# A change to a kernel

A Trainium2 kernel in raw Bass. Each change is traced through the code before it is run; then its result is given, and at the end why.

## The inputs

From the reference program:

~~~python
D_MODEL = 1024
BATCH = 1
SEQ = 256
DEPTH = 1
HG_HEADS = 4
HG_DK = 128
HG_DV = 128
HG_KEY_WIDTH = HG_HEADS * HG_DK
HG_WIDTH = HG_HEADS * HG_DV
HG_CHUNK = 64
MB_HEADS = 8
MB_DH = 64
MB_WIDTH = MB_HEADS * MB_DH
MB_BLOCK = 256
MB_TOPK = 3
MB_QCHUNK = 16
REL_BUCKETS = 32
REL_MAX_DIST = 128
N_GROUPS = 4
EXPERTS_PER_GROUP = 8
N_EXPERTS = N_GROUPS * EXPERTS_PER_GROUP
TOP_K = 2
EXPERT_HIDDEN = 512
MOE_BLOCK = 128
DN_ALPHA = (2.0 * DEPTH) ** 0.25
DN_BETA = (8.0 * DEPTH) ** -0.25
NORM_EPS = 1e-5
IN_SIZES = (HG_KEY_WIDTH, HG_KEY_WIDTH, HG_WIDTH, HG_WIDTH, MB_WIDTH, MB_WIDTH, MB_WIDTH, D_MODEL, D_MODEL)
IN_COLS = sum(IN_SIZES)
DEPTH_2 = 2
FOX_HEADS = 8
FOX_HEAD_DIM = 64
DIFF_HEADS = 4
DIFF_HEAD_DIM = 64
DIFF_V_DIM = 2 * DIFF_HEAD_DIM
FOX_WIDTH = FOX_HEADS * FOX_HEAD_DIM
DIFF_WIDTH = DIFF_HEADS * DIFF_V_DIM
MIX_WIDTH = FOX_WIDTH + DIFF_WIDTH
D_FF = 2816
Q_BLOCK = 128
ROPE_THETA = 10000.0
FFN_RES_WEIGHT = 0.5
IN_COLS_2 = int(sum(IN_SPLITS))
def setup_inputs(seed=0):
    out = dict(first_inputs(seed))
    for name, value in second_inputs(seed + 1).items():
        if name != "x":
            out[name + "_2"] = value
    return out
def setup_inputs(seed=0):
    import zlib
    import numpy as np
    out = dict(_drawn_inputs(seed))
    spreads = {}
    factors = {'lb_logits': 3.875,
     'hg_norm_g': 2.798,
     'rel_bias': 3.114,
     'b_group': 4.058,
     'b_expert': 4.35,
     'ffn1_norm_2': 4.287,
     'lambda_q1_2': 4.528,
     'diff_subln_2': 17.005,
     'ffn2_norm_2': 5.815,
     'final_norm_2': 7.493,
     'mix_norm_2': 2.973,
     'lambda_q2_2': 3.714,
     'lambda_k2_2': 3.305}
    for name, (base, spread) in spreads.items():
        noise = np.random.default_rng([zlib.crc32(name.encode()), seed]).standard_normal(out[name].shape)
        drawn = base * np.exp(spread * noise) if base else spread * noise
        out[name] = __import__('jax').numpy.asarray(drawn.astype(out[name].dtype))
    for name, factor in factors.items():
        out[name] = (out[name] * factor).astype(out[name].dtype)
    return out
~~~

## The kernel

This version passes the check below. Parts that the changes do not touch are left out, as marked.

~~~python
import math
from contextlib import ExitStack
import numpy as np
import concourse.bass as bass
from concourse import mybir
F32 = mybir.dt.float32
F32R = mybir.dt.float32r
I32 = mybir.dt.int32
ALU = mybir.AluOpType
ACT = mybir.ActivationFunctionType
AX = mybir.AxisListType
P = 128
T = 256
TT = T // P
D = 1024
KB = D // P
HG_HEADS = 4
SUB = 16
NSUB = T // SUB
MB_HEADS = 8
DH = 64
BUCKETS = 32
# ... lines 23 to 28 left out
LAYERS = 2
D_FF = 2816
CHUNKS = D_FF // P
EPS = 1e-5
ALPHA = 2.0 ** 0.25
NEG = -1e30
PER_SLOT = 24
SLOT = PER_SLOT * P
RING = 8
PLACES = (6, 7, 0, 1, 5)
HI_BUFS = 3
PART_A = 16
FIRST_RAW = 4
VCOLS = 256
V_SLOTS = 4
T_BLOCKS = 36
FIRST_SLOTS = 16 + 6
EXPERT_SLOTS = 4
MOE_SLOTS = EXPERTS * EXPERT_SLOTS
WIN = 32
PAIRED = 8
MIX_ORDER = ("d0", "d1", "v2", "d2", "d3", "f0", "f1", "v3", "f2", "f3", "v0", "v1")
WITH_FORGET = MIX_ORDER.index("v2")
FORGET_BANKS = (6, 7)
HEADS_AT = ("d0", "d1", "d2", "d3", "f0", "f1", "f2", "f3")
# ... lines 54 to 62 stand in the diff
ASSIGNED = T * TOP_K
ROUTER_AT = 8 * P
FIRST_UNITS = 22
LAYER_UNITS = len(MIX_ORDER)
LOCAL = T
SEEN = (slice(0, P), slice(P, 3 * P))
# ... lines 69 to 77 left out
    at, out = 0, {}
# ... lines 79 to 82 left out
PAIRS = KB // 2
# ... lines 84 to 87 left out
FIRST_V_UNIT = 9
# ... lines 89 to 109 left out
THIRDS = 3
FIRST_UNREAD = 8
THIRD = SLOT // THIRDS
FIRST_SPLIT = FIRST_SLOTS + 2 * (THIRDS - 1)
# ... lines 114 to 116 left out
        self.eng, self.sem, self.n = eng, sem, 0
# ... lines 118 to 131 left out
def program(nc, x_in, first_w, moe_w, layer_w, consts_in, late_in, iota_in, params_in, rows_in, b_v_in, out):
    ctx = ExitStack()
    with ctx:
        def sb(name, shape, dt=F32):
            return ctx.enter_context(nc.sbuf_tensor(name, shape, dt))
        def overlaid(name, shape, before, parts, after):
            with nc.sbuf_tensor(name, shape, F32) as first:
                pass
            if before:
                sb(f"{name}_before", [P, before])
            later = [sb(part, [P, *s], F32R) for part, s in parts.items()]
            if after:
                sb(f"{name}_after", [P, after])
            return first, *later
        sems = {}
        def S(name):
            if name not in sems:
                sems[name] = ctx.enter_context(nc.semaphore(name))
            return sems[name]
# ... lines 151 to 158 left out
        ring, lo_first, w_hi, lo_last = overlaid("ring", [P, RING, SLOT], 0, {
            "lo_first": (2, SLOT), "w_hi": (HI_BUFS, SLOT), "lo_last": (3, SLOT)}, 0)
        x_t = sb("x_t", [P, KB, T])
# ... lines 162 to 170 stand in the diff
        negb_tile = sb("negb", [P, 12])
# ... lines 172 to 177 left out
        band = sb("band", [P, 8, SUB])
        decays = sb("decays", [P, 2, 4 * NSUB])
# ... lines 180 to 190 stand in the diff
                n = math.prod(shape)
                v = area[:, at:at + n]
# ... lines 193 to 203 left out
        mq, mk, grow, bias = one["mq"], one["mk"], one["grow"], one["bias"]
# ... lines 205 to 210 left out
        bias_row = probs_t[0:8, 0, :, :].rearrange("p a t -> p (a t)")
# ... lines 212 to 225 left out
        counts_t = probs[0:EXPERTS, 2, :, :].rearrange("p a t -> p (a t)")
        three = carve({"qk": (16, T), "od": (4, T), "ncum": (T,), "ffn": (4, T),
# ... lines 228 to 239 stand in the diff
            return one["gates"][:, b, :] if b < 8 else one["gates_mid"][:, b - 8, :] if b < 12 else f_hg[:, b - 12, :]
# ... lines 241 to 279 left out
        def param(name, i, n=1, parts=P):
            at = p_at[name][0] + i
            return params[0:parts, at:at + n]
# ... lines 283 to 288 left out
        def norm_gain(value, b):
            if value > 3 * LAYERS:
                return param("final", b)
            return gain((value - 1) // 3, ("ffn1", "mix", "ffn2")[(value - 1) % 3], b)
        def lam_init(layer, i):
            at = c_at["lam_init"][0] + 2 * layer + i
            return consts[:, at:at + 1]
# ... lines 296 to 332 stand in the diff
        layer_full = [S(f"layer_full{i}") for i in range(len(PLACES))]
        moe_full = ring_full + [layer_full[i] for i in AREA_FULL]
# ... lines 335 to 341 left out
        ones, ident = const("ones"), const("ident")
        seen = probs[:, :, :, :].rearrange("p u j t -> p u (j t)")[:, :, 0:3 * P]
        seen_t = probs_t[:, :, :, :].rearrange("p u j t -> p u (j t)")[:, :, 0:3 * P]
        block = ctx.enter_context(nc.Block())
        @block.sync
        def _(sp):
# ... lines 348 to 396 left out
            for q in range(LAYERS * LAYER_SLOTS):
                at = q % len(PLACES)
                if q == len(PLACES) - 1:
# ... lines 400 to 406 stand in the diff
                    sp.wait_ge(S("qk_read"), PAIRED * layer + i + 1)
                    for b in range(P // 32):
                        to, of = slice(32 * b, 32 * b + 32), slice(32 * (b ^ 1), 32 * (b ^ 1) + 32)
                        sp.dma_start(partner[to, pair, :], qk[of, pair, :]).then_inc(partner_landed[i % 2], 16)
# ... lines 411 to 414 left out
            sp.wait_ge(S("stored"), 16 * PAIRS)
        @block.gpsimd
        def _(pool):
            own = Chain(pool, S("pool_own"))
# ... lines 419 to 432 stand in the diff
                    for unit in range(2 * (n % 2), 2 * (n % 2) + 2):
# ... lines 434 to 456 left out
            def front_folded(n):
                pool.wait_ge(S("x_updates"), PAIRS * (n - 1) + 2)
                pool.tensor_tensor(h_t[:, 0:2, :], x_t[:, 0:2, :], x_t[:, 2:4, :], ALU.add)\
                    .then_inc(S("x_by_pool"), 1)
# ... lines 461 to 469 stand in the diff
            pool.wait_ge(S("x_updates"), 3)
            own(pool.tensor_tensor(h_t[:, 0:2, :], h_t[:, 0:2, :], x_t[:, 4:6, :], ALU.add))
            pool.tensor_tensor(h_t[:, 0, :], h_t[:, 0, :], h_t[:, 1, :], ALU.add).then_inc(S("x_by_pool"), 1)
            pool.wait_ge(S("wide_done"), PAIRS)
# ... lines 474 to 500 left out
        def _(pe):
            def half(bank, i, parts=P):
                return ps[bank][0:parts, i * T:(i + 1) * T]
            def spread_factor(bank, n):
                pe.wait_ge(S("factor_ready"), n + 1)
                for j in range(TT):
                    m = pe.matmul(ps[bank][:, T + j * P:T + (j + 1) * P], r_tok[:, j:j + 1].to_broadcast([P, P]), ident,
                                  start=True, stop=True)
                m.then_inc(S("factor_spread"), 1)
# ... lines 510 to 907 left out
            combine(False, "wide_done")
# ... lines 909 to 915 stand in the diff
            def block_ready(value, k):
                pe.wait_ge(S("h_ready"), FIRST_H + KB * (value - 1) + k + 1)
            def swiglu(layer, f):
# ... lines 919 to 957 stand in the diff
                def evacuated(name):
                    if name[0] == "v":
                        pe.wait_ge(S("v_read"), V_SLOTS * (layer + 1) + VALUES_AT.index(name) + 1)
                    else:
                        pe.wait_ge(S("qk_read"), PAIRED * layer + HEADS_AT.index(name) + 1)
                def project(u):
                    q, bank = at + u, PROJECT_BANKS[u]
# ... lines 965 to 970 stand in the diff
                            block_ready(value, k)
                        if u == 1 and part == 1 and k == 0:
                            norm_sum(value)
                        first = part == k == 0 if u == 0 else k == 0
# ... lines 975 to 1139 left out
            for p in range(PAIRS):
# ... lines 1141 to 1150 stand in the diff
            def root(name, value, out_ap, in_ap, told):
# ... lines 1152 to 1339 left out
            with act.Fori(0, EXPERTS) as e:
# ... lines 1341 to 1343 left out
                with act.Fori(0, passes) as w:
# ... lines 1345 to 1355 left out
                    act.copy(y, ps[3][:, 0:T].rearrange("p (s n) -> p s n", s=2)).then_inc(S("y_ready"), 1)
            act.copy(lbs[:, 0:1], lbs[:, 4:5]).then_inc(S("moe_done"), 1)
            def hi_a(q):
                if q >= LAYERS * LAYER_SLOTS:
# ... lines 1360 to 1386 stand in the diff
            def table_for_root():
                act.activation(lbs[:, 1:2], lbs[:, 4:5], ACT.Sqrt)
# ... lines 1389 to 1399 stand in the diff
                    act.wait_ge(S("var_ready"), 4)
                    act.activation(stat[:, 0, :], stat[:, 1, :], ACT.Sqrt, bias=bias_mean, scale=1.0 / D)\
                        .then_inc(S("std_ready"), 1)
# ... lines 1403 to 1417 stand in the diff
                    m = act.activation(x_t[:, k, :], x_t[:, k, :], ACT.Identity, scale=param("ln2_g", k),
                                       bias=param("ln2_b", k))
                m.then_inc(S("x_updates"), 1)
            def mixer(layer):
# ... lines 1422 to 1428 stand in the diff
                        src = ps[FORGET_BANKS[j]][:, 0:VCOLS] if u == WITH_FORGET else \
# ... lines 1430 to 1448 left out
                def diff_squares(i):
                    act.wait_ge(S("pair_out"), PAIRED * layer + 2 * i + 2)
                    act.activation(sq[:, 2 * i:2 * i + 2, :], od[:, 2 * i:2 * i + 2, :], ACT.Square)\
# ... lines 1452 to 1459 stand in the diff
                hi_a(at + 4)
# ... lines 1461 to 1517 left out
            for k in range(KB):
                act.wait_ge(S("scaled"), 4 + k + 1)
                act.activation(h_hi[:, k, :], h_t[:, k, :], ACT.Identity, bias=first_bias[:, k:k + 1])\
                    .then_inc(S("h_hi_ready"), 1)
            for layer in range(LAYERS):
                swiglu(layer, 0)
# ... lines 1524 to 1532 stand in the diff
            own = Chain(dve, S("dve_own"))
            tt, ts, stt = dve.tensor_tensor, dve.tensor_scalar, dve.scalar_tensor_tensor
# ... lines 1535 to 1561 left out
            def split_lo(n):
                if n < 2:
                    for i in range(THIRDS):
                        dve.wait_ge(S("hi_a_ready"), first_split(n, i))
                        cols = slice(THIRD * i, THIRD * (i + 1))
                        tt(first_lo(n)[:, cols], first_raw(n)[:, cols], first_hi(n)[:, cols].bitcast(F32), ALU.subtract)\
                            .then_inc(S("lo_a_ready"), 1)
                    return
                dve.wait_ge(S("hi_a_ready"), first_split(n))
                cols = slice(0, first_width(n))
# ... lines 1572 to 1578 stand in the diff
                else:
                    m = stt(xb, pb, by, xb, ALU.mult, ALU.add)
                m.then_inc(S("x_updates"), 1)
# ... lines 1582 to 1584 left out
            def updated(value, of, by, banks=(4, 5, 6, 7)):
                update(of, 0, 1.0, by, banks)
                update(of, 1, 1.0, by, banks)
                tokens_lo(value, 0)
                tokens_lo(value, 1)
                update(of, 2, 1.0, by, banks)
                tokens_lo(value, 2)
                tokens_lo(value, 3)
# ... lines 1593 to 1601 stand in the diff
                dve.wait_ge(S("sq_folded"), 2 * value - 2)
                own(tt(sq[:, 0:2, :], sq[:, 0:2, :], sq[:, 4:6, :], ALU.add))
                tt(sq[:, 0, :], sq[:, 0, :], sq[:, 1, :], ALU.add).then_inc(S("sq_summed"), 1)
            def tokens_lo(value, k):
                dve.wait_ge(S("h_hi_ready"), FIRST_H + KB * (value - 1) + k + 1)
                if value == 1:
                    stt(h_lo[:, k, :], h_t[:, k, :], first_bias[:, k:k + 1], h_hi[:, k, :].bitcast(F32),
                        ALU.add, ALU.subtract).then_inc(S("h_ready"), 1)
                    return
                stt(h_lo[:, k, :], x_t[:, k, :], norm_gain(value, k), h_hi[:, k, :].bitcast(F32),
                    ALU.mult, ALU.subtract).then_inc(S("h_ready"), 1)
            def lo_a(q, cols=None):
                if q >= LAYERS * LAYER_SLOTS:
                    return
                cols = cols or a_part(q)
                dve.wait_ge(S("hi_a_ready"), FIRST_SPLIT + q + 1)
                m = tt(lo_of(q)[:, cols], ring[:, PLACES[q % len(PLACES)], cols], hi_of(q)[:, cols].bitcast(F32),
                       ALU.subtract)
# ... lines 1620 to 1628 stand in the diff
                dve.wait_ge(S("std_ready"), n + 1)
                dve.reciprocal(r_tok[:], r_tok[:]).then_inc(S("factor_ready"), 1)
                dve.wait_ge(S("factor_spread"), min(n, 3) + 1)
            def half_of(bank):
                return ps[bank][:, 0:T]
            def second_norm():
# ... lines 1635 to 1643 left out
                for i in range(2):
                    dve.wait_ge(S("sq_ready"), PAIRS + 2 * i + 2)
                    a, b = sq[:, 4 * i:4 * i + 2, :], sq[:, 4 * i + 2:4 * i + 4, :]
                    tt(h_t[:, 4 + 2 * i:6 + 2 * i, :], a, b, ALU.add).then_inc(S("folded"), 1)
                lo_a(0, slice(D, PART_A * P))
                dve.wait_ge(S("sum_ready"), 4)
# ... lines 1650 to 1656 stand in the diff
                        .then_inc(S("scaled"), 1)
                    if k >= 2:
                        tokens_lo(1, k - 2)
# ... lines 1660 to 1673 stand in the diff
                pair = x_t[:, 2 * p:2 * p + 2, :]
                tt(pair, pair, over(stat[:, 2, :], 2), ALU.mult).then_inc(S("scaled"), 1)
# ... lines 1676 to 1734 left out
            mask = const("band").rearrange("p (d t) -> p d t", d=SUB)
# ... lines 1736 to 1743 stand in the diff
# ... lines 1744 to 1811 left out
# ... lines 1812 to 1818 stand in the diff
# ... lines 1819 to 2011 left out
# ... lines 2012 to 2042 stand in the diff
                def evacuate(u):
                    dve.wait_ge(S("a_used"), sum(n % LAYER_SLOTS != FFN2_AT - 1 for n in range(at + u + 1)))
# ... lines 2045 to 2182 left out
                lo_a(at + 17)
# ... lines 2184 to 2200 stand in the diff
    t = np.arange(T)
    bucket = np.arange(T, dtype=np.int64)
    half = BUCKETS // 2
# ... lines 2204 to 2209 left out
    band = (np.arange(SUB)[None, None, :] == (idx % SUB)[:, None, None] + np.arange(SUB)[None, :, None])
# ... lines 2211 to 2232 left out
def sub_blocks(w):
    k, n = w.shape
    return w.reshape(k // P, P, n // P, P).transpose(1, 2, 0, 3)
def flat(*parts):
    return np.concatenate([p.reshape(P, -1) for p in parts], axis=1)
def slots(a, n):
    full = np.zeros((P, n * SLOT), np.float32)
    full[:, :a.shape[1]] = a
    return full.reshape(P, n, SLOT).transpose(1, 0, 2)
# ... lines 2242 to 2244 left out
        part = w[:, v * VCOLS:(v + 1) * VCOLS].reshape(KB, P, VCOLS).transpose(1, 0, 2)
# ... lines 2246 to 2249 left out
FORGET = slice(3 * MB_HEADS * DH, 3 * MB_HEADS * DH + 8)
def layouts(i):
    w, b = i["w_in"][0], i["b_in"][0]
    at = {}
    first = 0
    for name, n in (("q", 512), ("f", 512), ("v", 512), ("g", 512), ("mq", 512), ("mk", 512), ("mv", 512),
                    ("ga", 1024), ("gb", 1024)):
        at[name] = slice(first, first + n)
# ... lines 2258 to 2267 left out
    for e in range(EXPERTS):
        up = i["w_gate_up"][0, e].reshape(KB, P, 2, GROUP, P).transpose(1, 0, 3, 2, 4)
        down = i["w_down"][0, e].reshape(4, P, D).transpose(1, 0, 2)
        moe_w[4 * e:4 * e + 4] = slots(flat(up, down), 4)
    layer_w = np.empty((LAYERS * LAYER_SLOTS, P, SLOT), np.float32)
    for n in range(LAYERS):
# ... lines 2274 to 2282 stand in the diff
        heads = {"d": (sub_blocks(dq), sub_blocks(dk)), "f": (sub_blocks(fq), sub_blocks(fk))}
# ... lines 2284 to 2327 left out
~~~

## The check

Each version is built for the chip and then run in the instruction-level simulator with its race detector on. The run must end, and the outputs must be finite and agree with the reference within bounds. A version can fail by a data race, a semaphore race, a deadlock, NaN or inf, wrong values, a read of memory that it has not written, or a refusal by the build. The simulator fills memory that was never written with NaN and refuses most reads of bytes that still belong to an earlier tile.

## Change 1, to the kernel above

~~~diff
--- before.py
+++ after.py
@@ -54,9 +54,11 @@
 VALUES_AT = ("v2", "v3", "v0", "v1")
 PARTNERS_AFTER = {1: (0, 1), 3: (2,), 4: (3,)}
 MIX_SLOTS = len(MIX_ORDER) + 4
-MIX_AT = CHUNKS
+GU_SLOTS = -(-CHUNKS * 2 * KB // PER_SLOT)
+FFN_SLOTS = GU_SLOTS + KB
+MIX_AT = FFN_SLOTS
 FFN2_AT = MIX_AT + MIX_SLOTS
-LAYER_SLOTS = FFN2_AT + CHUNKS
+LAYER_SLOTS = FFN2_AT + FFN_SLOTS
 LAYER_AT = FIRST_SLOTS + MOE_SLOTS
 WINDOWS = T // WIN
 GROUP = P // WIN
@@ -162,9 +164,9 @@
         h_t = sb("h_t", [P, KB, T])
         sq = sb("sq", [P, KB, T])
         stat = sb("stat", [P, 4, T])
-        vtok = sb("vtok", [P, TT, D])
-        probs = sb("probs", [P, 4, TT, T])
-        probs_t = sb("probs_t", [P, 2, TT, T])
+        vtok, hid_vtok = overlaid("vtok", [P, TT, D], 0, {"hid_vtok": (4, 2, T)}, 0)
+        probs, hid_probs = overlaid("probs", [P, 4, TT, T], 0, {"hid_probs": (4, 2, T)}, 0)
+        probs_t, hid_probs_t = overlaid("probs_t", [P, 2, TT, T], 0, {"hid_probs_t": (2, 2, T)}, 0)
         small = sb("small", [P, 4, 4, TT])
         meta = sb("meta", [1, 2 * EXPERTS], I32)
         lbs = sb("lbs", [P, 24])
@@ -180,11 +182,12 @@
         r_tok = sb("r_tok", [P, TT])
         AREA = 13824
         SPLIT = 2 * (KB + 3) * T
-        area, hi_front, _, lo_front, hi_back, lo_back, _, h_hi, h_lo, hid_hi, hid_lo = overlaid(
+        area, hi_front, skip_front, lo_front, hi_back, lo_back, _, h_split, hid_own = overlaid(
             "area", [P, AREA], 0,
             {"hi_front": (4, T), "skip_front": (8, T), "lo_front": (4, T), "hi_back": (4, T), "lo_back": (4, T),
              "skip_back": (AREA - SPLIT - 24 * T,),
-             "h_hi": (KB, T), "h_lo": (KB, T), "hid_hi": (3, T), "hid_lo": (3, T)}, 0)
+             "h_split": (2, KB, T), "hid_own": (3, 2, T)}, 0)
+        h_hi, h_lo = h_split[:, 0], h_split[:, 1]
         def carve(sizes, limit=AREA):
             at, got = 0, {}
             for name, shape in sizes.items():
@@ -228,12 +231,13 @@
                        "late": (late_n,)}, AREA - SPLIT)
         qk, od, ncum = three["qk"], three["od"], three["ncum"]
         partner = h_t
-        gated, hidden = three["ffn"][:, 0:2, :], three["ffn"][:, 2:4, :]
+        gate_pair = three["ffn"].rearrange("p (n s) t -> p n s t", n=2)
         pair_t = (probs_t[:, :, :, :].rearrange("p u j t -> p u (j t)"),
                   three["ffn"].rearrange("p (u j) t -> p u (j t)", u=2))
         scratch = nc.dram_tensor("bias_rows_dram", [8, 2 * T], F32, kind="Internal").ap()
         copies = nc.dram_tensor("bias_copies_dram", [P, MB_HEADS * 2 * T], F32, kind="Internal").ap()
-        ps = [ctx.enter_context(nc.psum_tensor(f"bank{i}", [P, 512], F32)) for i in range(8)]
+        bank = ctx.enter_context(nc.psum_tensor("bank", [P, 8, 512], F32))
+        ps = [bank[:, i, :] for i in range(8)]
         ring_full = [S(f"ring_full{i}") for i in range(RING)]
         partner_landed = [S("even_partner_landed"), S("odd_partner_landed")]
         def gate_rows(b):
@@ -296,37 +300,74 @@
         def halves(bank):
             return ps[bank][:, :].rearrange("p (a t) -> p a t", a=2)
         MIXED_BANKS = (2, 3, 1, 0)
-        GATE_BANKS = ((0, 1, 2, 3), MIXED_BANKS)
+        GATE_BANKS = (4, 6, 0, 2)
+        FIRST_GATE_BANKS = (2, 0, 4, 6)
+        DOWN_BANKS = (0, 2, 4, 6)
+        FIRST_DOWN_BANKS = (4, 6, 0, 2)
         PROJECT_BANKS = (0, 1, 6, 0, 1, 0, 1, 0, 1, 0, 1, 0)
         def is_ffn(q):
             return not MIX_AT <= q % LAYER_SLOTS < FFN2_AT
-        def ends_update(q):
-            return q % LAYER_SLOTS in (CHUNKS - 1, FFN2_AT - 1, LAYER_SLOTS - 1)
-        def update_of(q):
-            return 3 + 3 * (q // LAYER_SLOTS) + (CHUNKS - 1, FFN2_AT - 1, LAYER_SLOTS - 1).index(q % LAYER_SLOTS)
-        def ffn_slots(q):
-            return sum(is_ffn(n) for n in range(q + 1))
+        def has_b(q):
+            n = q % LAYER_SLOTS
+            return is_ffn(q) and (n if n < MIX_AT else n - FFN2_AT) < GU_SLOTS - 1
+        def b_parts(q):
+            return sum(has_b(n) for n in range(q + 1))
+        def wide_before(value):
+            return PAIRS * (2 if value > 2 else value - 1) + PAIRS * sum(v % 3 == 1 for v in range(4, value))
         def a_part_used(eng, q):
             if q % LAYER_SLOTS == FFN2_AT - 1:
-                eng.wait_ge(S("wide_done"), PAIRS * update_of(q))
+                eng.wait_ge(S("wide_done"), wide_before(4 + 3 * (q // LAYER_SLOTS)) + PAIRS)
             else:
                 eng.wait_ge(S("a_used"), sum(n % LAYER_SLOTS != FFN2_AT - 1 for n in range(q + 1)))
         def slot_consumed(eng, q):
-            if not is_ffn(q):
+            if has_b(q):
+                eng.wait_ge(S("b_used"), b_parts(q))
+            else:
                 a_part_used(eng, q)
-            elif ends_update(q):
-                eng.wait_ge(S("wide_done"), PAIRS * update_of(q))
+        def gate_up_place(at, c, side, k):
+            slot, block = divmod(2 * KB * c + KB * side + k, PER_SLOT)
+            return at + slot, block * P
+        def chunk_done(eng, at, c):
+            q = at + c // 3 * 2 + (c % 3 > 0)
+            if c % 3 == 2:
+                eng.wait_ge(S("b_used"), b_parts(q))
             else:
-                eng.wait_ge(S("b_used"), sum(is_ffn(n) and not ends_update(n) for n in range(q + 1)))
+                a_part_used(eng, q)
+        def parts_of(at, c):
+            q = at + c // 3 * 2
+            return ((q, "a"),) if c % 3 == 0 else ((q, "b"), (q + 1, "a")) if c % 3 == 1 else ((q + 1, "b"),)
+        def hid_split(c):
+            at = 2 * c
+            for part in (hi_front, skip_front, lo_front, hi_back):
+                if at < part.shape[1]:
+                    return part[:, at:at + 2, :]
+                at -= part.shape[1]
+            if c < 14:
+                return hid_vtok[:, c - 10, :, :]
+            if c < 18:
+                return hid_probs[:, c - 14, :, :]
+            if c < 20:
+                return hid_probs_t[:, c - 18, :, :]
+            return hid_own[:, c - 20, :, :]
+        def slot_width(q):
+            n = q % LAYER_SLOTS
+            if is_ffn(q):
+                n = n if n < MIX_AT else n - FFN2_AT
+                return SLOT if n < GU_SLOTS - 1 else PART_A * P if n == GU_SLOTS - 1 else CHUNKS * P
+            return KB * (VCOLS + 8) if n == MIX_AT + WITH_FORGET else PART_A * P
+        def norm_bank(value):
+            return 4 if value % 3 == 2 else 2
         def lo_of(q):
             place = PLACES[q % len(PLACES)]
             return lo_first[:, place, :] if place < 2 else lo_last[:, place - 5, :]
         def hi_of(q):
             return w_hi[:, q % HI_BUFS, :]
-        part_a, part_b = slice(0, PART_A * P), slice(PART_A * P, SLOT)
-        values_forget = slice(0, KB * (VCOLS + 8))
         def a_part(q):
-            return values_forget if q % LAYER_SLOTS == MIX_AT + WITH_FORGET else part_a
+            n = q % LAYER_SLOTS
+            odd = has_b(q) and (n if n < MIX_AT else n - FFN2_AT) % 2
+            return slice(0, KB * P if odd else PART_A * P if has_b(q) else slot_width(q))
+        def b_part(q):
+            return slice(a_part(q).stop, SLOT)
         EXPERT_SLOT_USED = ("expert_slot0_used", "expert_slot1_used", "expert_slot2_used", "down_done")
         def settled(eng):
             eng.sem_inc(S("waits_passed"), 1)
@@ -400,7 +441,8 @@
                     sp.wait_ge(S("moe_done"), 1)
                 elif q >= len(PLACES):
                     slot_consumed(sp, q - len(PLACES))
-                sp.dma_start(ring[:, PLACES[at], :], layer_w[q]).then_inc(layer_full[at], 16)
+                cols = slice(0, slot_width(q))
+                sp.dma_start(ring[:, PLACES[at], cols], layer_w[q][:, cols]).then_inc(layer_full[at], 16)
                 layer, n = divmod(q - len(PLACES), LAYER_SLOTS)
                 for i in PARTNERS_AFTER.get(n - MIX_AT, ()):
                     pair = slice(2 * i, 2 * i + 2)
@@ -419,14 +461,14 @@
             pool.memset(h_t[:], 0.0).then_inc(S("band_p_zero"), 1)
             own(pool.memset(bias_row[:, T:2 * T], NEG))
             pool.wait_ge(S("bias_row_ready"), 1)
-            pool.dma_start(scratch, bias_row).then_inc(S("bias_stored"), 16)
-            pool.wait_ge(S("bias_stored"), 16)
+            pool.dma_start(scratch, bias_row).then_inc(S("bias_moved"), 16)
+            pool.wait_ge(S("bias_moved"), 16)
             rows_of = MB_HEADS * 2 * T
             pool.dma_start(copies, bass.AP(tensor=scratch.tensor, offset=0, ap=[[0, P], [1, rows_of]]))\
-                .then_inc(S("bias_copied"), 16)
-            pool.wait_ge(S("bias_copied"), 16)
+                .then_inc(S("bias_moved"), 16)
+            pool.wait_ge(S("bias_moved"), 2 * 16)
             src = bass.AP(tensor=copies.tensor, offset=P - 1, ap=[[rows_of - 1, P], [2 * T, MB_HEADS], [1, LOCAL]])
-            pool.dma_start(bias, src).then_inc(S("bias_loaded"), 16)
+            pool.dma_start(bias, src).then_inc(S("bias_moved"), 16)
             def attention():
                 for n in range(MB_HEADS // 2):
                     pool.wait_ge(S("recip_ready"), n + 1)
@@ -461,9 +503,9 @@
             def scaled(layer, f):
                 for c in range(CHUNKS):
                     n = CHUNKS * (2 * layer + f) + c
-                    pool.wait_ge(S("silu_done"), n + 1)
-                    sg = gated[:, n % 2, :]
-                    pool.tensor_tensor(sg, sg, stat[:, 3, :], ALU.mult).then_inc(S("silu_scaled"), 1)
+                    pool.wait_ge(S("gate_scaled"), n + 1)
+                    up = gate_pair[:, n % 2, 1, :]
+                    pool.tensor_tensor(up, up, stat[:, 3, :], ALU.mult).then_inc(S("up_scaled"), 1)
             attention()
             pool.wait_ge(S("x_updates"), 2)
             own(pool.tensor_tensor(h_t[:, 0:2, :], x_t[:, 0:2, :], x_t[:, 2:4, :], ALU.add))
@@ -909,7 +951,7 @@
             second_norm_sums()
             def norm_sum(value):
                 pe.wait_ge(S("sq_summed"), value - 1)
-                pe.matmul(half(4, 0), ones, sq[:, 0, :], start=True, stop=True).then_inc(S("sum_ready"), 1)
+                pe.matmul(half(norm_bank(value), 0), ones, sq[:, 0, :], start=True, stop=True).then_inc(S("sum_ready"), 1)
             def weight_product(out_ap, q, at, b_hi, b_lo, start, stop, **flags):
                 return product(out_ap, hi_of(q)[:, at:at + P], lo_of(q)[:, at:at + P], b_hi, b_lo,
                                start, stop, **flags)
@@ -919,39 +961,55 @@
                 at = LAYER_SLOTS * layer + FFN2_AT * f
                 first_chunk = CHUNKS * (2 * layer + f)
                 value = 3 * layer + 1 + 2 * f
+                gate_banks, down_banks = (FIRST_GATE_BANKS, FIRST_DOWN_BANKS) if value == 1 else (GATE_BANKS, DOWN_BANKS)
                 def gate_up(c):
-                    q, bank = at + c, GATE_BANKS[f][c % 4]
-                    pe.wait_ge(S("lo_a_ready"), FIRST_SPLIT + q + 1)
+                    first_bank = gate_banks[c % 4]
                     if c >= 4:
-                        pe.wait_ge(S("hid_made"), first_chunk + c - 3)
+                        pe.wait_ge(S("halves_summed"), first_chunk + c - 3)
+                    elif value > 1 and first_bank == norm_bank(value):
+                        pe.wait_ge(S("var_ready"), 3 + value)
+                    elif value == 1 and first_bank == 4:
+                        pe.wait_ge(S("var_ready"), 4)
+                    if c == 0 and layer and not f:
+                        block_ready(value, 5)
                     order = [(side, k) for side in range(2) for k in range(KB)]
                     for side, k in sorted(order, key=lambda n: n[1]) if c == 0 else order:
+                        q, at_block = gate_up_place(at, c, side, k)
+                        if k == 0 and (c % 3 == 1 or side == 0):
+                            if c % 3 == 2 or c % 3 == 1 and side == 0:
+                                pe.wait_ge(S("lo_b_ready"), b_parts(q))
+                            else:
+                                pe.wait_ge(S("lo_a_ready"), FIRST_SPLIT + q + 1)
                         if c == 0 and side == 0:
                             block_ready(value, k)
                         if value > 1 and c == 1 and side == 1 and k == 0:
                             norm_sum(value)
-                        m = weight_product(half(bank, side), q, (side * KB + k) * P, h_hi[:, k, :], h_lo[:, k, :],
-                                           start=side == k == 0, stop=k == KB - 1, skip_group_check=True)
+                        cols = slice(at_block, at_block + P)
+                        pe.matmul(halves(first_bank + side), hi_of(q)[:, cols], h_split[:, :, k, :],
+                                  start=k == 0, stop=False, skip_group_check=True)
+                        m = pe.matmul(half(first_bank + side, 0), lo_of(q)[:, cols], h_hi[:, k, :],
+                                      start=False, stop=k == KB - 1, skip_group_check=True)
+                        if c % 3 == 1 and side == 0 and k == KB - 1:
+                            m.then_inc(S("b_used"), 1)
+                    m.then_inc(S("b_used" if c % 3 == 2 else "a_used"), 1)
+                def down(j):
+                    q, to = at + GU_SLOTS + j, down_banks[j // 2] + j % 2
+                    pe.wait_ge(S("lo_a_ready"), FIRST_SPLIT + q + 1)
+                    last_in = max(c for c in range(CHUNKS) if gate_banks[c % 4] == down_banks[j // 2])
+                    pe.wait_ge(S("halves_summed"), first_chunk + last_in + 1)
+                    for c in range(CHUNKS):
+                        if j == 0:
+                            pe.wait_ge(S("hid_made"), first_chunk + c + 1)
+                        cols = slice(c * P, (c + 1) * P)
+                        pe.matmul(halves(to), hi_of(q)[:, cols], hid_split(c), start=c == 0, stop=False,
+                                  skip_group_check=True)
+                        m = pe.matmul(half(to, 0), lo_of(q)[:, cols], hid_split(c)[:, 0, :], start=False,
+                                      stop=c == CHUNKS - 1, skip_group_check=True)
                     m.then_inc(S("a_used"), 1)
-                def down(c):
-                    q, n = at + c, first_chunk + c
-                    pe.wait_ge(S("lo_b_ready"), ffn_slots(q))
-                    pe.wait_ge(S("hid_made"), n + 1)
-                    for j in range(KB):
-                        m = weight_product(half(4 + j // 2, j % 2), q, (2 * KB + j) * P, hid_hi[:, n % 3, :],
-                                           hid_lo[:, n % 3, :], start=c == 0 and j % 2 == 0, stop=c == CHUNKS - 1,
-                                           skip_group_check=True)
-                        if c == CHUNKS - 1 and j % 2:
-                            m.then_inc(S("wide_done"), 1)
-                    if c < CHUNKS - 1:
-                        m.then_inc(S("b_used"), 1)
-                gate_up(0)
-                gate_up(1)
-                for c in range(2, CHUNKS):
+                for c in range(CHUNKS):
                     gate_up(c)
-                    down(c - 2)
-                down(CHUNKS - 2)
-                down(CHUNKS - 1)
+                for j in range(KB):
+                    down(j)
             def mixer(layer):
                 at = LAYER_SLOTS * layer + MIX_AT
                 value = 3 * layer + 2
@@ -965,6 +1023,8 @@
                     pe.wait_ge(S("lo_a_ready"), FIRST_SPLIT + q + 1)
                     if bank in PROJECT_BANKS[:u]:
                         evacuated(MIX_ORDER[max(n for n in range(u) if PROJECT_BANKS[n] == bank)])
+                    if u == 0:
+                        block_ready(value, 5)
                     order = [(part, k) for part in range(2) for k in range(KB)]
                     for part, k in sorted(order, key=lambda n: n[1]) if u == 0 else order:
                         if u == 0 and part == 0:
@@ -1141,10 +1201,10 @@
                 pe.wait_ge(S("sq_ready"), PAIRS * (1 + 3 * LAYERS) + p + 1)
                 for k in (2 * p, 2 * p + 1):
                     for j in range(TT):
-                        last = pe.matmul(ps[4][:, j:j + 1], sq[:, k, j * P:(j + 1) * P], ones[:, 0:1],
+                        last = pe.matmul(ps[0][:, j:j + 1], sq[:, k, j * P:(j + 1) * P], ones[:, 0:1],
                                          start=k == j == 0, stop=k == KB - 1, skip_group_check=True)
             last.then_inc(S("sum_ready"), 1)
-            spread_factor(4, 3)
+            spread_factor(0, 3)
         @block.scalar
         def _(act):
             own = Chain(act, S("act_own"))
@@ -1360,27 +1420,34 @@
                     return
                 act.wait_ge(layer_full[q % len(PLACES)], 16 * (LAYER_FULL[q % len(PLACES)] + q // len(PLACES) + 1))
                 if q >= HI_BUFS:
-                    a_part_used(act, q - HI_BUFS)
+                    slot_consumed(act, q - HI_BUFS)
                 cols = a_part(q)
                 act.copy(hi_of(q)[:, cols], ring[:, PLACES[q % len(PLACES)], cols]).then_inc(S("hi_a_ready"), 1)
             def hi_b(q):
-                if q >= HI_BUFS and is_ffn(q - HI_BUFS):
-                    slot_consumed(act, q - HI_BUFS)
-                act.copy(hi_of(q)[:, part_b], ring[:, PLACES[q % len(PLACES)], part_b]).then_inc(S("hi_b_ready"), 1)
+                if has_b(q) and q < LAYERS * LAYER_SLOTS:
+                    cols = b_part(q)
+                    act.copy(hi_of(q)[:, cols], ring[:, PLACES[q % len(PLACES)], cols]).then_inc(S("hi_b_ready"), 1)
+            def hi_parts(at, c):
+                for q, part in parts_of(at, c):
+                    if part == "a":
+                        hi_a(q)
+                    else:
+                        hi_b(q)
             def square(p):
                 pair = slice(2 * p, 2 * p + 2)
                 act.activation(sq[:, pair, :], x_t[:, pair, :], ACT.Square).then_inc(S("sq_ready"), 1)
-            def tokens_hi(value, q_before):
+            def pair_hi(value, p):
+                act.wait_ge(S("x_updates"), PAIRS * (1 + value) + p + 1)
+                for k in (2 * p, 2 * p + 1):
+                    act.activation(h_hi[:, k, :], x_t[:, k, :], ACT.Copy, scale=norm_gain(value, k))\
+                        .then_inc(S("h_hi_ready"), 1)
+                square(p)
+            def mixed_tokens_hi(value, q_before):
                 for p in range(PAIRS):
                     act.wait_ge(S("x_updates"), PAIRS * (1 + value) + p + 1)
-                    if p == 0 and q_before % LAYER_SLOTS != FFN2_AT - 1:
-                        a_part_used(act, q_before)
                     if p == PAIRS - 1:
                         a_part_used(act, q_before)
-                    for k in (2 * p, 2 * p + 1):
-                        act.activation(h_hi[:, k, :], x_t[:, k, :], ACT.Copy, scale=norm_gain(value, k))\
-                            .then_inc(S("h_hi_ready"), 1)
-                    square(p)
+                    pair_hi(value, p)
             def norm_root(value, function):
                 root("var_ready", 3 + value, stat[:, 0, :], stat[:, 1, :], "std_ready")
                 act.activation(lbs[:, 1:2], lbs[:, 4:5], function)
@@ -1389,11 +1456,21 @@
             def swiglu(layer, f):
                 at = LAYER_SLOTS * layer + FFN2_AT * f
                 value = 3 * layer + 1 + 2 * f
-                if at:
-                    tokens_hi(value, at - 1)
+                def copy_halves(c):
+                    n = CHUNKS * (2 * layer + f) + c
+                    first_bank = (GATE_BANKS if at else FIRST_GATE_BANKS)[c % 4]
+                    chunk_done(act, at, c)
+                    if n >= 2:
+                        act.wait_ge(S("hid_made"), n - 1)
+                    act.copy(gate_pair[:, n % 2], bank[:, first_bank:first_bank + 2, T:2 * T])\
+                        .then_inc(S("halves_copied"), 1)
+                if f:
+                    mixed_tokens_hi(value, at - 1)
                     table_for_root()
+                if f or not at:
+                    hi_b(at)
+                    hi_b(at + 1)
                 hi_a(at + 2)
-                hi_b(at)
                 if at:
                     norm_root(value, ACT.Silu)
                 else:
@@ -1403,15 +1480,30 @@
                     act.activation(lbs[:, 1:2], lbs[:, 4:5], ACT.Silu)
                 for c in range(CHUNKS):
                     n = CHUNKS * (2 * layer + f) + c
+                    copy_halves(c)
                     act.wait_ge(S("gate_scaled"), n + 1)
-                    sg = gated[:, n % 2, :]
+                    sg = gate_pair[:, n % 2, 0, :]
                     act.activation(sg, sg, ACT.Silu).then_inc(S("silu_done"), 1)
-                    if c:
-                        hi_a(at + c + 2)
-                    if c < CHUNKS - 1:
-                        hi_b(at + c + 1)
+                    if c + 4 < CHUNKS:
+                        hi_parts(at, c + 4)
+                    elif c != CHUNKS - 3:
+                        hi_a(at + GU_SLOTS + (0, 0, 1, 2)[c + 4 - CHUNKS])
                     if not at and RESIDUAL_AT <= c < RESIDUAL_AT + PAIRS:
                         second_norm_made(c - RESIDUAL_AT)
+                if value < 3 * LAYERS:
+                    table_for_root()
+                for j in range(KB):
+                    if j < KB - 1:
+                        hi_a(at + GU_SLOTS + 3 + j)
+                        if f and j >= KB - 3:
+                            hi_b(at + GU_SLOTS + 3 + j)
+                    if j % 2:
+                        p = j // 2
+                        if value < 3 * LAYERS:
+                            pair_hi(value + 1, p)
+                        else:
+                            act.wait_ge(S("x_updates"), PAIRS * (2 + 3 * LAYERS) + p + 1)
+                            square(p)
             def second_norm_made(p):
                 act.wait_ge(S("scaled"), 4 + KB + p + 1)
                 for k in (2 * p, 2 * p + 1):
@@ -1422,7 +1514,7 @@
                 at = LAYER_SLOTS * layer + MIX_AT
                 value = 3 * layer + 2
                 def evacuate(u):
-                    slot_at = sum(is_ffn(n) or n % LAYER_SLOTS != FFN2_AT - 1 for n in range(at + u + 1))
+                    slot_at = sum(n % LAYER_SLOTS != FFN2_AT - 1 for n in range(at + u + 1))
                     act.wait_ge(S("a_used"), slot_at)
                     i = int(MIX_ORDER[u][1])
                     for j in range(TT):
@@ -1452,8 +1544,6 @@
                         .then_inc(S("od_sq_ready"), 1)
                 def mixed_hi(lo, hi):
                     act.copy(h_hi[:, lo:hi, :], h_t[:, lo:hi, :]).then_inc(S("mix_hi_ready"), 1)
-                tokens_hi(value, at - 1)
-                table_for_root()
                 hi_a(at + 2)
                 norm_root(value, ACT.Exp)
                 hi_a(at + 3)
@@ -1524,9 +1614,6 @@
                 mixer(layer)
                 swiglu(layer, 1)
             table_for_root()
-            for p in range(PAIRS):
-                act.wait_ge(S("x_updates"), PAIRS * (2 + 3 * LAYERS) + p + 1)
-                square(p)
             root("var_ready", 4 + 3 * LAYERS, r_tok[:], r_tok[:], "std_ready")
         @block.vector
         def _(dve):
@@ -1572,7 +1659,7 @@
                 tt(first_lo(n)[:, cols], first_raw(n)[:, cols], first_hi(n)[:, cols].bitcast(F32), ALU.subtract)\
                     .then_inc(S("lo_a_ready"), 1)
             def update(value, p, x_by, by, banks=(4, 5, 6, 7)):
-                dve.wait_ge(S("wide_done"), PAIRS * (value - 1) + p + 1)
+                dve.wait_ge(S("wide_done"), wide_before(value) + p + 1)
                 xb, pb = x_t[:, 2 * p:2 * p + 2, :], halves(banks[p])
                 if by == 1.0:
                     m = stt(xb, xb, x_by, pb, ALU.mult, ALU.add)
@@ -1593,9 +1680,16 @@
                 update(of, 3, 1.0, by, banks)
                 for k in range(4, KB):
                     tokens_lo(value, k)
+            def ffn_update(value, at, p):
+                a_part_used(dve, at + GU_SLOTS + 2 * p + 1)
+                first_bank = (DOWN_BANKS if at else FIRST_DOWN_BANKS)[p]
+                xb = x_t[:, 2 * p:2 * p + 2, :]
+                own(stt(xb, bank[:, first_bank:first_bank + 2, 0:T], 0.5, xb, ALU.mult, ALU.add))
+                stt(xb, bank[:, first_bank:first_bank + 2, T:2 * T], 0.5, xb, ALU.mult, ALU.add)\
+                    .then_inc(S("x_updates"), 1)
             def rms_factor(value):
                 dve.wait_ge(S("sum_ready"), 4 + value)
-                ts(stat[:, 1, :], ps[4][:, 0:T], 1.0 / D, EPS, ALU.mult, ALU.add).then_inc(S("var_ready"), 1)
+                ts(stat[:, 1, :], half_of(norm_bank(value)), 1.0 / D, EPS, ALU.mult, ALU.add).then_inc(S("var_ready"), 1)
                 dve.wait_ge(S("std_ready"), 3 + value)
                 return dve.reciprocal(stat[:, 3, :], stat[:, 0, :])
             def squares_summed(value):
@@ -1620,9 +1714,17 @@
                 if cols.stop == a_part(q).stop:
                     m.then_inc(S("lo_a_ready"), 1)
             def lo_b(q):
-                dve.wait_ge(S("hi_b_ready"), ffn_slots(q))
-                tt(lo_of(q)[:, part_b], ring[:, PLACES[q % len(PLACES)], part_b], hi_of(q)[:, part_b].bitcast(F32),
-                   ALU.subtract).then_inc(S("lo_b_ready"), 1)
+                if has_b(q) and q < LAYERS * LAYER_SLOTS:
+                    cols = b_part(q)
+                    dve.wait_ge(S("hi_b_ready"), b_parts(q))
+                    tt(lo_of(q)[:, cols], ring[:, PLACES[q % len(PLACES)], cols], hi_of(q)[:, cols].bitcast(F32),
+                       ALU.subtract).then_inc(S("lo_b_ready"), 1)
+            def lo_parts(at, c):
+                for q, part in parts_of(at, c):
+                    if part == "a":
+                        lo_a(q)
+                    else:
+                        lo_b(q)
             def factor_of_tokens(bank, sums, n):
                 dve.wait_ge(S("sum_ready"), sums)
                 ts(r_tok[:], ps[bank][:, 0:TT], 1.0 / D, EPS, ALU.mult, ALU.add).then_inc(S("var_ready"), 1)
@@ -1650,7 +1752,7 @@
                 ts(r_tok[:], ps[1][:, 0:TT], 1.0 / D, EPS, ALU.mult, ALU.add).then_inc(S("var_ready"), 1)
                 dve.wait_ge(S("std_ready"), 3)
                 dve.reciprocal(r_tok[:], r_tok[:]).then_inc(S("factor_ready"), 1)
-                lo_a(1, slice(0, D))
+                lo_a(1)
                 dve.wait_ge(S("factor_spread"), 3)
                 for k in range(KB):
                     stt(h_t[:, k, :], x_t[:, k, :], gain_first[:, k:k + 1], ps[1][:, T:2 * T], ALU.mult, ALU.mult)\
@@ -1660,14 +1762,14 @@
                 own.mark(dve.tensor_copy(stat[:, 2, :], ps[1][:, T:2 * T]))
                 tokens_lo(1, KB - 2)
                 tokens_lo(1, KB - 1)
-                lo_a(1, slice(D, PART_A * P))
+                lo_b(0)
             def first_factor():
                 dve.wait_ge(S("sum_ready"), 5)
                 own(ts(bias_mean, ps[6][:, 0:1], 1.0 / D, EPS, ALU.mult, ALU.add))
                 own(tt(stat[:, 1, :], stat[:, 2, :], half_of(4), ALU.mult))
                 own(stt(stat[:, 1, :], half_of(5), 2.0, stat[:, 1, :], ALU.mult, ALU.add))
                 tt(stat[:, 1, :], stat[:, 1, :], stat[:, 2, :], ALU.mult).then_inc(S("var_ready"), 1)
-                lo_a(2)
+                lo_b(1)
                 dve.wait_ge(S("std_ready"), 4)
                 own(dve.reciprocal(stat[:, 3, :], stat[:, 0, :]))
             def residual_scaled(p):
@@ -1736,8 +1838,7 @@
             def band_spread():
                 dve.wait_ge(S("band_turned"), 1)
                 turned = ps[4][:, 0:T].rearrange("p (j h d) -> p h j d", j=TT, h=4)[:, :, :, 0:SUB]
-                dve.tensor_copy(band[:].rearrange("p (h j) d -> p h j d", h=4), turned).then_inc(S("band_copied"), 1)
-                dve.wait_ge(S("band_copied"), 1)
+                own(dve.tensor_copy(band[:].rearrange("p (h j) d -> p h j d", h=4), turned))
                 own(tt(wide, over(band[:], SUB, 3), over(mask, 8, 1), ALU.mult))
                 own(dve.tensor_reduce(band[:], wide.rearrange("p n d t -> p n t d"), AX.X, ALU.add))
             def intra():
@@ -1812,7 +1913,7 @@
             lag(7)
             lag(8)
             split_lo(7)
-            dve.wait_ge(S("bias_loaded"), 16)
+            dve.wait_ge(S("bias_moved"), 3 * 16)
             scores_in(0)
             lag(9)
             lag(10)
@@ -2012,31 +2113,53 @@
             def swiglu(layer, f):
                 at = LAYER_SLOTS * layer + FFN2_AT * f
                 value = 3 * layer + 1 + 2 * f
+                if f:
+                    lo_b(at)
                 if at:
                     squares_summed(value)
-                    lo_a(at + 2)
+                    if f:
+                        lo_b(at + 1)
                     own(rms_factor(value))
                 else:
                     first_factor()
                 for c in range(CHUNKS):
-                    n, bank = CHUNKS * (2 * layer + f) + c, GATE_BANKS[f][c % 4]
-                    dve.wait_ge(S("a_used"), sum(i % LAYER_SLOTS != FFN2_AT - 1 for i in range(at + c + 1)))
-                    sg, hid = gated[:, n % 2, :], hidden[:, n % 2, :]
-                    tt(sg, ps[bank][:, 0:T], stat[:, 3, :], ALU.mult).then_inc(S("gate_scaled"), 1)
+                    n = CHUNKS * (2 * layer + f) + c
+                    first_bank = (GATE_BANKS if at else FIRST_GATE_BANKS)[c % 4]
+                    dve.wait_ge(S("halves_copied"), n + 1)
+                    both, sg, hid = gate_pair[:, n % 2], gate_pair[:, n % 2, 0, :], gate_pair[:, n % 2, 1, :]
+                    tt(both, bank[:, first_bank:first_bank + 2, 0:T], both, ALU.add).then_inc(S("halves_summed"), 1)
+                    dve.wait_ge(S("halves_summed"), n + 1)
+                    tt(sg, sg, stat[:, 3, :], ALU.mult).then_inc(S("gate_scaled"), 1)
                     if f == 0 and c == 4:
                         layer_constants(layer)
-                    lo_b(at + c)
-                    dve.wait_ge(S("silu_scaled"), n + 1)
-                    own(tt(hid, sg, ps[bank][:, T:2 * T], ALU.mult))
-                    own(dve.tensor_copy(hid_hi[:, n % 3, :], hid))
-                    tt(hid_lo[:, n % 3, :], hid, hid_hi[:, n % 3, :].bitcast(F32), ALU.subtract)\
-                        .then_inc(S("hid_made"), 1)
-                    if c:
-                        lo_a(at + c + 2)
+                    if c + 3 < CHUNKS:
+                        lo_parts(at, c + 3)
+                    elif c != CHUNKS - 2:
+                        lo_a(at + GU_SLOTS + (0, 0, 1)[c + 3 - CHUNKS])
+                    dve.wait_ge(S("silu_done"), n + 1)
+                    dve.wait_ge(S("up_scaled"), n + 1)
+                    own(tt(hid, sg, hid, ALU.mult))
+                    hid_hi, hid_lo = hid_split(c)[:, 0, :], hid_split(c)[:, 1, :]
+                    own(dve.tensor_copy(hid_hi, hid))
+                    tt(hid_lo, hid, hid_hi.bitcast(F32), ALU.subtract).then_inc(S("hid_made"), 1)
                     if not at and RESIDUAL_AT <= c < RESIDUAL_AT + PAIRS:
                         residual_scaled(c - RESIDUAL_AT)
                 if not at:
                     dve.wait_ge(S("x_updates"), 3 * PAIRS)
+                for j in range(KB):
+                    p = j // 2
+                    if j % 2:
+                        ffn_update(value + 2, at, p)
+                    if j < KB - 2:
+                        lo_a(at + GU_SLOTS + 2 + j)
+                    if j == KB - 2:
+                        for q in (at + FFN_SLOTS, at + FFN_SLOTS + 1):
+                            lo_a(q)
+                            if f:
+                                lo_b(q)
+                    if j % 2 and value < 3 * LAYERS:
+                        tokens_lo(value + 1, 2 * p)
+                        tokens_lo(value + 1, 2 * p + 1)
             def mixer(layer):
                 at = LAYER_SLOTS * layer + MIX_AT
                 value = 3 * layer + 2
@@ -2184,17 +2307,12 @@
             dve.wait_ge(S("late_loaded"), 16)
             for layer in range(LAYERS):
                 swiglu(layer, 0)
-                updated(3 * layer + 2, 3 + 3 * layer, 0.5)
                 mixer(layer)
                 updated(3 * layer + 3, 4 + 3 * layer, 1.0, MIXED_BANKS)
                 swiglu(layer, 1)
-                if layer < LAYERS - 1:
-                    updated(3 * layer + 4, 5 + 3 * layer, 0.5)
-            for p in range(PAIRS):
-                update(2 + 3 * LAYERS, p, 1.0, 0.5)
-            factor_of_tokens(4, 4 + 3 * LAYERS + 1, 3 + 3 * LAYERS)
+            factor_of_tokens(0, 4 + 3 * LAYERS + 1, 3 + 3 * LAYERS)
             for k in range(KB):
-                stt(h_t[:, k, :], x_t[:, k, :], param("final", k), ps[4][:, T:2 * T], ALU.mult, ALU.mult)\
+                stt(h_t[:, k, :], x_t[:, k, :], param("final", k), ps[0][:, T:2 * T], ALU.mult, ALU.mult)\
                     .then_inc(S("h_made"), 1)
 def constant_tables():
     idx = np.arange(P)
@@ -2274,9 +2392,11 @@
         at_n = n * LAYER_SLOTS
         for first, name in ((0, "ffn1"), (FFN2_AT, "ffn2")):
             gu, down = i[f"{name}_w_gate_up_2"][n], i[f"{name}_w_down_2"][n]
-            gate, up = sub_blocks(gu[:, :D_FF]), sub_blocks(gu[:, D_FF:])
-            for c in range(CHUNKS):
-                layer_w[at_n + first + c] = flat(gate[:, c], up[:, c], down[c * P:(c + 1) * P])
+            gate_up = np.stack([sub_blocks(gu[:, :D_FF]), sub_blocks(gu[:, D_FF:])], axis=2)
+            layer_w[at_n + first:at_n + first + GU_SLOTS] = slots(flat(gate_up), GU_SLOTS)
+            by_block = down.reshape(CHUNKS, P, KB, P).transpose(1, 2, 0, 3)
+            for j in range(KB):
+                layer_w[at_n + first + GU_SLOTS + j] = slots(flat(by_block[:, j]), 1)[0]
         w2 = i["w_in_2"][n]
         fq, fk, fv, _, dq, dk, dv = np.split(w2, np.cumsum([512, 512, 512, 8, 512, 512]), axis=1)
         v = token_major(np.concatenate([fv, dv], axis=1))
~~~

### Trace

1. Hunks in order.
- Constants: GU_SLOTS = ceil(22·16/24) = 15, FFN_SLOTS = 23, MIX_AT = 23, FFN2_AT = 39, LAYER_SLOTS = 62.
- `vtok`, `probs`, `probs_t` gain F32R overlays. `area` gets `h_split` and `hid_own`. `gate_pair` replaces `gated`/`hidden`.
- PSUM becomes one tensor `bank`, with `ps` as views.
- Bank tables, slot accounting, `hid_split`, `slot_width`, `norm_bank`, `a_part`, `b_part` are new or rewritten.
- SP loads only `slot_width` columns. Pool merges three bias semaphores into `bias_moved` and scales the up half.
- PE: new `gate_up`, `down`, `block_ready(value, 5)`, final norm in bank 0.
- ACT: `hi_parts`, `copy_halves`, `pair_hi`, down-phase loop. DVE: `ffn_update`, `lo_parts`, new swiglu, `own` for the band copy.
- Host: new packing.

2. Do the overlays fit? `hid_vtok` is 4·2·256 = 2048 floats against 2·1024. `hid_probs` is 2048 against 2048, and `hid_probs_t` 1024 against 1024. In `area`: 24T = 6144, skip_back = 13824−5632−6144 = 2048, `h_split` = 4096, `hid_own` = 1536; the sum is 13824. Nine names receive nine values, so space is unchanged.

3. Does `hid_split` give 22 distinct places? The four parts have 4, 8, 4, 4 rows: chunks 0–1, 2–5, 6–7, 8–9. Then 10–13 use vtok, 14–17 probs, 18–19 probs_t, 20–21 `hid_own[0:2]`. The area rows used are 0–20T, which are `qk` (16T) and `od` (4T). `ncum` is 20–21T and `ffn` 21–25T by the printed order, so `gate_pair` is disjoint. Whether `layer_constants` at c == 4 uses such scratch is left out.

4. Does host packing match? `sub_blocks` gives [P, n, KB, P]; stacking on axis 2 gives block 16c + 8·side + k, exactly `2 * KB * c + KB * side + k`. Down gives [P, KB, CHUNKS, P], and `cols = slice(c * P, (c + 1) * P)` reads block c of output block j. 22·128 = 2816 fits the slot of 3072, and `slot_width` loads exactly it.

5. Part accounting. An even slot holds chunk 3i (16 blocks, part a) and side 0 of chunk 3i+1 (8 blocks, part b). An odd slot holds side 1 of 3i+1 (8 blocks, a) and chunk 3i+2 (16 blocks, b). Slot 14 holds only chunk 21.
- PE increments: c=0 a_used; c=1 side 0 b_used, end a_used; c=2 b_used. `chunk_done`: c=1 asks a_used through slot at+1; c=2 asks b_parts(at+1) = 2; c=21 asks a_used through at+14. All agree.
- In both slot kinds part b is consumed last, so `slot_consumed` via b_used also covers part a. Mixer slot 38 uses wide_done: wide_before(4)+4 = 12 for layer 0, and 16 for layer 1. FFN updates no longer count there; consistent.

6. Is each part split exactly once? ACT before the loop: chunk 3 via `hi_a(at + 2)`, chunks 0–2 by the earlier calls plus `hi_b(at)`, `hi_b(at+1)`. In the loop c=0 does chunk 4 and c=17 does chunk 21. Then c=18, 20, 21 do down slots 15, 16, 17; c=19 skips. Down j=0..6 does slots 18..24, the last two being the next section's first two, with `hi_b` only for f=1.
- DVE: c=0 does chunk 3, c=18 chunk 21, c=19 slot 15, c=21 slot 16; j=0..5 does 17..22; j=6 does 23, 24 and their b parts when f. For layer 1, f=0, ACT skips `hi_b(at)` because the earlier j=5,6 did it. At the end, q = 124 is stopped by both guards. `lo_a(1)` has stop D, equal to the odd slot's a_part stop, so it increments.

7. Can these waits close a cycle? ACT c=0: `hi_a(3)` waits b_used 1, PE's chunk 1 side 0, whose `lo_b(0)` precedes the loop. ACT c=3: `hi_a(5)` waits for chunk 4 side 0; `lo_b(2)` comes at DVE c=1. ACT c=18: slot 15 waits for chunk 19 side 0, whose low part came at DVE c=16. Down: ACT j=1 `hi_a(19)` waits down(1), needing `lo_a(16)` from DVE c=21. DVE j=1 then updates, runs `lo_a(18)` (ACT j=0), and `tokens_lo` waits ACT's pair_hi 0, which waits only for that update. j=5: down(5) needs slot 20, lowered at DVE j=3. j=6: down(6) needs slot 21, lowered at DVE j=4. SP's slot waits are for slot q−5, which is earlier than ACT's q−3. In the first section DVE's `lo_b(0)` waits for ACT, which by then has all `scaled` and `h_hi` done. No cycle.

8. PSUM values. `start=k == 0` on `halves(first_bank + side)` covers the entire bank. The following low product without start adds to half 0 only. The Trainium skill's PSUM page says a first matmul clears bits for its whole bank; each side has its own bank, so the interleaved c=0 order clears nothing foreign. Half 0 + half 1 is hi·hi + lo·hi + hi·lo, complete.

9. PSUM reuse. `gate_up(c)` waits halves_summed for c−4, and the sum follows ACT's copy. ACT copies half 1 and DVE reads half 0 of the same banks, which could collide, but `dve.wait_ge(S("halves_copied"), n + 1)` separates them. DVE takes one PSUM input and one SBUF input, as required.
- Norm: bank 2 for values 3, 4, 6; chunk 3 uses bank 2 and waits var_ready 3+value. Value 1: chunk 2 on bank 4 waits var_ready 4, after banks 4, 5, 6 were read.
- Value 3: chunk 2 on banks 0, 1 comes after `norm_sum`, hence after all mixer updates. Value 4: chunk 0 on banks 4, 5 meets down pair 2; `block_ready(value, 5)` follows that update. Chunk 1 comes after all eight blocks.
- Mixer u=0 in bank 0: in layer 0 it held pair 2, and the added `block_ready(value, 5)` covers it. The final sums in bank 0 wait for sq of pair 0, after its update.
- Down value 1: bank 4 last held chunk 18, 6 chunk 19, 0 chunk 21, 2 chunk 20; `last_in` computes these, and hid_made 22 precedes anyway.

10. SBUF hazards in the gate pair. n waits hid_made n−1, so chunk n−2 has left the buffer. Pool waits gate_scaled, after the self-waited halves_summed, and writes the up half. DVE waits silu_done and up_scaled before the product. Chains of `own` separate hid, hid_hi and hid_lo. `pair_hi` overwrites h_hi only after a down update, when all gate products are finished. vtok, probs and qk are rewritten by the mixer only after projections that PE issues behind down; PE completes matmuls in order per the Trainium skill's TensorE page.

11. Counts of x_updates: `pair_hi(2, p)` asks 12+p+1, and DVE first waits for 12. The last asks 33..36 = 9·4, matching. `bias_moved`: each DMA starts after the previous full count, so 16, 32 and 48 are unambiguous.

12. The name `bank` is shadowed by parameters only inside helpers that use `ps`; `copy_halves` and `ffn_update` have no local `bank`. Engine-level code left out could rebind it, which is not shown.

13. Weighing: no printed line yields a fault. The riskiest new access is the hid storage over qk, od, vtok and probs, read by PE in down; `pe.wait_ge(S("hid_made"), first_chunk + c + 1)` closes its read, and in-order PE with the evacuation waits closes its reuse. The remaining risk is unseen scratch use in `layer_constants`. The forecast is a pass.

Verdict before the run: it passes the check (chance of passing: 82 in 100).

### Result

The version passed the check.

## Why change 1 passed

A near version failed with a data race:

~~~text
RaceCondition: Single-core race (core 0)
WRITE(w_hi) without proper synchronization with prior op READ(w_hi) which is DVE instruction #1523, but this WRITE is only synchronized with DVE instructions through #1522.
Prior Instruction I-14225 : DVE TensorTensor wait:S[hi_a_ready]>=148 out=[dt.float32r@lo_last_set+6144:[[9216, 128], [1, 2816]]] in=[dt.float32@ring_set+21504:[[24576, 128], [1, 2816]], dt.float32@w_hi_set+3072:[[9216, 128], [1, 2816]]] op=AluOpType.subtract  update:S[lo_a_ready]++1
Current Instruction I-11664 : ACT TensorCopy out=[dt.float32r@w_hi_set+5120:[[9216, 128], [1, 1024]]] in=[dt.float32@ring_set+17408:[[24576, 128], [1, 1024]]]  update:S[hi_b_ready]++1
~~~

From that version to this one:

~~~diff
--- before.py
+++ after.py
@@ -1425,5 +1425,5 @@
                 act.copy(hi_of(q)[:, cols], ring[:, PLACES[q % len(PLACES)], cols]).then_inc(S("hi_a_ready"), 1)
             def hi_b(q):
-                if has_b(q):
+                if has_b(q) and q < LAYERS * LAYER_SLOTS:
                     cols = b_part(q)
                     act.copy(hi_of(q)[:, cols], ring[:, PLACES[q % len(PLACES)], cols]).then_inc(S("hi_b_ready"), 1)
@@ -1715,5 +1715,5 @@
                     m.then_inc(S("lo_a_ready"), 1)
             def lo_b(q):
-                if has_b(q):
+                if has_b(q) and q < LAYERS * LAYER_SLOTS:
                     cols = b_part(q)
                     dve.wait_ge(S("hi_b_ready"), b_parts(q))
@@ -2156,5 +2156,5 @@
                         for q in (at + FFN_SLOTS, at + FFN_SLOTS + 1):
                             lo_a(q)
-                            if f and q < LAYERS * LAYER_SLOTS:
+                            if f:
                                 lo_b(q)
                     if j % 2 and value < 3 * LAYERS:
~~~

The easiest break is the tail of the last FFN, where the split runs two slots ahead. There `at` = 62 + 39 = 101, so in ACT's down loop j = 5 and 6 reach slots 124 and 125, while only 124 slots (0 to 123) exist. `hi_a` returns at once for them, and with it goes `slot_consumed(act, q - HI_BUFS)`, the only wait that protects the `w_hi` buffer. `hi_b` has no such wait. `has_b(124)` is true because 124 % 62 = 0. The line that keeps it right is `if has_b(q) and q < LAYERS * LAYER_SLOTS:` in `hi_b`.

The near version lacked that bound. Its ACT write at `w_hi_set+5120` is 3072 + 2048: buffer 124 % 3 = 1, part b of slot 124, read from ring place 5 (15360 + 2048 = 17408). The DVE read waits for `hi_a_ready` 148 = 26 + 121 + 1, so it is `lo_a(121)`, which reads the same buffer. Nothing orders the two.

On DVE, the near version's call already carried the bound. This version moves it into `lo_b`, with the same effect. For real slots, `hi_a(q)` precedes `hi_b(q)` on ACT and, from slot 3 on, has waited for slot q − 3. This rule comes from the code and the message.

The trace in hindsight. The forecast was right. Step 6 decided it: "q = 124 is stopped by both guards".
Step 10 is false in "`pair_hi` overwrites h_hi only after a down update": `mixed_tokens_hi` also calls it, after mixer updates, with `a_part_used(act, q_before)` before the last pair.
Step 9 is false in "hid_made 22 precedes anyway" for `down(0)`: it waits for `hid_made` chunk by chunk, so its first matmul into bank 4 needs only the first chunk's count, and the `last_in` wait on `halves_summed` asks for chunk 18.
Step 12 is false in "shadowed by parameters only": `project` binds it locally by `q, bank = at + u, PROJECT_BANKS[u]`.
Steps 3, 10 and 12 rested partly on left-out lines: scratch in `layer_constants`, mixer reuse, and possible rebinding of `bank`. The simulator pass settles those doubts for the checker only; on a chip they are not run.

To carry over. When a look-ahead split runs past the last slot and one helper's early return also skips the buffer-reuse wait, check that every companion helper relying on that wait has the same bound.
